# A change to a kernel

A Trainium2 kernel in raw Bass. Each change is traced through the code before it is run; then its result is given, and at the end why.

## The inputs

From the reference program:

~~~python
D_MODEL = 1024
BATCH = 1
SEQ = 256
DEPTH = 2
N_EVEN = (DEPTH + 1) // 2
N_ODD = DEPTH // 2
D_FF = 2816
NORM_EPS = 1e-6
ATTN_HEADS = 8
HEAD_DIM = 64
ATTN_WIDTH = ATTN_HEADS * HEAD_DIM
ROT_DIM = HEAD_DIM // 4
ROPE_THETA = 500000.0
MOBA_BLOCK = 256
MOBA_TOPK = 3
MOBA_Q_CHUNK = 32
LRU_WIDTH = 512
LRU_HEADS = 8
LRU_HEAD_DIM = LRU_WIDTH // LRU_HEADS
LRU_CONV = 4
LRU_C = 8.0
AB_IN = 3 * ATTN_WIDTH + 2 * LRU_WIDTH
AB_OUT = ATTN_WIDTH + LRU_WIDTH
SC_WIDTH = D_MODEL
SC_CONV = 3
D_MIX = D_MODEL
S5_WIDTH = D_MIX // 2
S5_GROUP_CH = 16
S5_GROUPS = S5_WIDTH // S5_GROUP_CH
S5_STATE = 64
S5_CHUNK = 128
GLA_WIDTH = D_MIX - S5_WIDTH
GLA_HEADS = 4
GLA_DK = GLA_WIDTH // 2
GLA_HEAD_K = GLA_DK // GLA_HEADS
GLA_HEAD_V = GLA_WIDTH // GLA_HEADS
GLA_GATE_RANK = 16
GLA_GATE_TAU = 16.0
GLA_CHUNK = 64
IN_SPLITS = (S5_WIDTH, S5_WIDTH + GLA_DK, S5_WIDTH + 2 * GLA_DK, S5_WIDTH + 2 * GLA_DK + GLA_WIDTH, S5_WIDTH + 2 * GLA_DK + 2 * GLA_WIDTH)
N_EXPERTS = 8
def setup_inputs(seed=0):
    out = dict(first_inputs(seed))
    for name, value in second_inputs(seed + 1).items():
        if name != "x":
            out[name + "_2"] = value
    return out
def setup_inputs(seed=0):
    import zlib
    import numpy as np
    out = dict(_drawn_inputs(seed))
    spreads = {}
    factors = {'lru_gate_a_b': 7.186,
     'lru_gate_x_b': 7.593,
     'mod_b_2': 3.749,
     's5_lam_re_2': 64.0,
     's5_lam_im_2': 29.344,
     's5_log_dt_2': 32.472,
     's5_b_re_2': 33.512,
     's5_b_im_2': 43.824,
     's5_c_re_2': 46.816,
     's5_c_im_2': 40.544,
     's5_b_glu_2': 51.32,
     'gla_b_alpha_2': 8.0,
     'gla_head_gain_2': 5.431,
     'moe_b_router_2': 4.804,
     'ln_ffn_b_2': 3.464}
    for name, (base, spread) in spreads.items():
        noise = np.random.default_rng([zlib.crc32(name.encode()), seed]).standard_normal(out[name].shape)
        drawn = base * np.exp(spread * noise) if base else spread * noise
        out[name] = jnp.asarray(drawn.astype(out[name].dtype))
    for name, factor in factors.items():
        out[name] = (out[name] * factor).astype(out[name].dtype)
    return out
~~~

## The kernel

This version passes the check below. Parts that the changes do not touch are left out, as marked.

~~~python
from contextlib import ExitStack
import numpy as np
import concourse.bass as bass
from concourse import mybir
F32 = mybir.dt.float32
F32R = mybir.dt.float32r
I32 = mybir.dt.int32
ALU = mybir.AluOpType
ACT = mybir.ActivationFunctionType
AX = mybir.AxisListType
P = 128
S = 256
NT = S // P
D = 1024
KD = D // P
# ... lines 16 to 19 left out
NE = 8
BLK = 1024
EPS = 1e-6
LN_EPS = 1e-5
ALPHA = 4.0 ** 0.25
# ... lines 25 to 34 stand in the diff
FSTART = [0]
for kind, n in SUBS:
    FSTART.append(FSTART[-1] + (n if kind in ("ffn", "moe") else 0))
COLS = {}
_at = 0
for name, n in [("c", KD), ("norm_pre", 6 * KD), ("conv_w", 16), ("conv_b", 4), ("ga_b", 4),
                ("gx_b", 4), ("lam", 4), ("c_conv", 3 * KD), ("mod_b", 96), ("s5_d", 8),
# ... lines 42 to 45 left out
CONST = {}
# ... lines 47 to 52 left out
class Chain:
    def __init__(self, eng, sem):
        self.eng, self.sem, self.n, self.reg = eng, sem, 0, 0
    def link(self, ins):
        self.n += 1
        ins.then_inc(self.sem, 1)
        self.eng.wait_ge(self.sem, self.reg + self.n)
def ge(eng, sm, n, dyn=0):
    if not isinstance(dyn, int):
        eng.wait_ge(sm, dyn + n)
    elif n + dyn > 0:
        eng.wait_ge(sm, n + dyn)
def program(nc, A, out):
    with ExitStack() as ctx:
        def sb(name, shape, dt=F32):
            return ctx.enter_context(nc.sbuf_tensor(name, shape, dt))
        def sem(name):
            return ctx.enter_context(nc.semaphore(name))
        raw_gu = [sb(f"raw_gu{i}", [P, 2 * BLK]) for i in range(2)]
        raw_d = [sb(f"raw_d{i}", [P, BLK]) for i in range(2)]
        wh_gu = [sb(f"wh_gu{i}", [P, 2, KD, P], F32R) for i in range(2)]
        wl_gu = [sb(f"wl_gu{i}", [P, 2, KD, P], F32R) for i in range(2)]
        wh_d = [sb(f"wh_d{i}", [P, BLK], F32R) for i in range(2)]
        wl_d = [sb(f"wl_d{i}", [P, BLK], F32R) for i in range(2)]
        X = sb("residual", [P, NT, D])
        XH, XL = sb("xT_hi", [P, KD, S], F32R), sb("xT_lo", [P, KD, S], F32R)
        MH, ML = sb("mixT_hi", [P, KD, S], F32R), sb("mixT_lo", [P, KD, S], F32R)
        ROW = sb("rows", [P, 3 * D])
        cst = sb("const", [P, NCONST])
# ... lines 82 to 88 stand in the diff
        s5i = sb("s5i", [P, 32], I32)
        wau = sb("w_alpha", [16, S])
        RW = sb("router_w", [P, KD, NE])
        scr = sb("scratch", [P, 16384])
        PA = ctx.enter_context(nc.psum_tensor("acc", [P, 4, 512], F32))
        PB = ctx.enter_context(nc.psum_tensor("work", [P, 4, 512], F32))
        def C(name, i=0, n=1):
            return col[:, COLS[name][0] + i:COLS[name][0] + i + n]
# ... lines 97 to 99 left out
        ones, eps_rms, eps_ln = (small[:, i:i + 1] for i in range(3))
        ss, rs, mu, nmu = (small[:, 8 + 2 * i:10 + 2 * i] for i in range(4))
        lru_k, lru_t = small[:, 16:20], [small[:, 20 + 4 * i:24 + 4 * i] for i in range(5)]
        c_act = small[:, 40:48]
        smax, nmax, ssum, srec = (small[:, 48 + 4 * i:52 + 4 * i] for i in range(4))
        gss, grs = small[:, 64:72], small[:, 72:80]
        rt = [small[:, 80 + 16 * i:96 + 16 * i].rearrange("p (t e) -> p t e", t=NT) for i in range(8)]
        rt1 = [small[:, 208 + 2 * i:210 + 2 * i] for i in range(6)]
        def view(at, n):
            return scr[:, at:at + n]
        XN = view(0, 2048).rearrange("p (t d) -> p t d", t=NT)
        XTF = view(2048, 2048).rearrange("p (k s) -> p k s", k=KD)
        TMP = view(2048, 2048).rearrange("p (t d) -> p t d", t=NT)
        SG = [view(4096 + 256 * i, 256) for i in range(2)]
        HF = [view(4608 + 256 * i, 256) for i in range(2)]
        ACC = view(5120, 2048).rearrange("p (t d) -> p t d", t=NT)
# ... lines 116 to 121 stand in the diff
        PR = [view(5136 + 384 * i, 384) for i in range(2)]
        PT = [view(5904 + 384 * i, 384) for i in range(2)]
        XC, RR, II, AA, TH, UU = (view(6672 + 1024 * i, 1024) for i in range(6))
        ROT = view(12816, 2048).rearrange("p (k s) -> p k s", k=8)
        LGW = ROW[:, 1024:2048].rearrange("p (g t m) -> p g t m", g=2, t=4)
        CXT = [view(256 * i, 256) for i in range(2)]
        CM = [view(512 + 258 * i, 258) for i in range(2)]
        CY = [view(1100 + 256 * i, 256) for i in range(2)]
        UT = view(0, 1024).rearrange("p (k s) -> p k s", k=4)
        QG, KG = view(1024, 512), view(1536, 512)
        AL = view(2048, 256)
        VG = view(2304, 1024).rearrange("p (t d) -> p t d", t=NT)
        GO = view(3328, 1024).rearrange("p (t d) -> p t d", t=NT)
        BT, DF, QS, KS = (view(4352 + 512 * i, 512) for i in range(4))
        MT = view(6400, 1024)
        LT = view(7424, 512)
        GJ = view(7936, 128)
        SC = ROW[:, 0:1536].rearrange("p (w h i) -> p w h i", w=3, h=4)
        OG = ROW[:, 1536:2560].rearrange("p (t d) -> p t d", t=NT)
        HG = ROW[:, 2560:3072]
        SBM = [view(1024 + 512 * i, 512).rearrange("p (c t m) -> p c t m", c=2, t=2) for i in range(2)]
        W = view(2048, 1024).rearrange("p (c t s) -> p c t s", c=2, t=2)
        PP = [view(3072 + 512 * i, 512) for i in range(4)]
        YT = view(5120, 1024).rearrange("p (k s) -> p k s", k=4)
        CRAW = view(6144, 1024).rearrange("p (c t h) -> p c t h", c=2, t=16)
        CS = ROW[:, 0:1536].rearrange("p (c t h) -> p c t h", c=3, t=16)
        GL = view(2048, 1024).rearrange("p (k s) -> p k s", k=4)
        cols_in, consts_in, x_in, router_in = (sem(n) for n in ("cols_in", "consts_in", "x_in", "router_in"))
        gain_in, lruw_in, ln_in, headgain_in, alphaw_in = (
            sem(n) for n in ("gain_in", "lruw_in", "ln_in", "headgain_in", "alphaw_in"))
        s5b_in, s5c_in = [sem(f"s5b_in{i}") for i in range(2)], sem("s5c_in")
        gu_landed = [sem(f"gu_landed{i}") for i in range(2)]
        d_landed = [sem(f"d_landed{i}") for i in range(2)]
# ... lines 155 to 163 stand in the diff
        t_evac = sem("t_evac")
        mix_h, mix_l = sem("mix_h"), sem("mix_l")
        gt_ps = sem("gt_ps")
        a = {n: sem("ab_" + n) for n in (
            "v_sb", "rot", "roped", "scores", "masked", "nmax", "exp", "probs", "pT", "pT_sb", "av",
            "conv", "gates", "sig", "la", "ea", "neg", "root", "rec", "gelu")}
        c_x, c_y = sem("c_x_copied"), sem("c_y")
        g = {n: sem("gla_" + n) for n in (
            "vg_sb", "z", "zabs", "zexp", "diff", "exp", "qks", "scores", "masked", "o", "sq",
            "root", "gout", "og", "oT")}
        s = {n: sem("s5_" + n) for n in (
            "table", "c_ready", "bu", "bu_used", "prod", "y", "ysum", "gelu", "yh", "yl", "sig", "gated")}
        logits, route_d, route_e, moe_acc, out_done = (
            sem(n) for n in ("logits", "route_d", "route_e", "moe_acc", "out_done"))
        T_OF = {"ab": 16, "mix2": 9}
        TSTART = [0]
        for kind, _ in SUBS:
            TSTART.append(TSTART[-1] + T_OF.get(kind, 0))
        MIXES = {"ab": 5, "c": 8, "mix2": 3}
# ... lines 183 to 188 stand in the diff
        def c_bank(n, i):
            return (PA if n % 2 else PB)[:, i, 0:S]
        block = ctx.enter_context(nc.Block())
        @block.sync
        def _(sp):
            sp.dma_start(col[:, :], A["cols"]).then_inc(cols_in, 16)
            sp.dma_start(cst[:, :], A["consts"]).then_inc(consts_in, 16)
            def load(n, dyn=0):
                k = n % 2
                ge(sp, gu_lo, n - 1, dyn)
# ... lines 199 to 207 stand in the diff
            if NU % 2:
                load(NU - 1)
            sp.wait_ge(x_done, len(SUBS))
            sp.dma_start(out.rearrange("(t p) d -> p t d", p=P), X[:, :, :]).then_inc(out_done, 16)
            sp.wait_ge(out_done, 16)
        @block.scalar
        def _(act):
            def hi_gu(n, dyn=0):
                k = n % 2
                act.wait_ge(gu_landed[k], dyn * 8 + 16 * (n // 2 + 1))
                ge(act, gu_used, n - 1, dyn)
                act.activation(wh_gu[k][:, :, :, :].rearrange("p a k n -> p (a k n)"), raw_gu[k][:, :],
                               ACT.Copy).then_inc(gu_hi, 1)
            def hi_d(n, dyn=0):
                k = n % 2
                act.wait_ge(d_landed[k], dyn * 8 + 16 * (n // 2 + 1))
                ge(act, d_used, n - 1, dyn)
                act.activation(wh_d[k][:, :], raw_d[k][:, :], ACT.Copy).then_inc(d_hi, 1)
            def hi(n, dyn=0):
                hi_gu(n, dyn)
                hi_d(n, dyn)
            sums = [0]
            def squares(t, src, bias=None):
                ge(act, sq_done, sums[0])
                act.activation(JUNK, src, ACT.Square, accum_out=ss[:, t:t + 1],
                               **({} if bias is None else {"bias": bias})).then_inc(sq_done, 1)
                sums[0] += 1
            def root(eps):
                act.wait_ge(sq_done, sums[0])
                act.activation(rs, ss, ACT.Sqrt, bias=eps, scale=1.0 / D).then_inc(root_done, 1)
            def pre(b):
                if b < SECOND:
                    if b == 0:
                        act.wait_ge(x_in, 16)
                        act.wait_ge(small_ready, 1)
                    else:
                        act.wait_ge(x_done, b)
                    for t in range(NT):
                        squares(t, X[:, t, :])
# ... lines 247 to 250 left out
            def post(b):
                if b < SECOND:
                    act.wait_ge(d_used, START[b + 1])
                    for t in range(NT):
                        squares(t, tile2(PA[:, 2 * t:2 * t + 2, :]))
                    root(eps_rms)
                else:
                    act.wait_ge(mean_done, b - SECOND + 1)
                    for t in range(NT):
# ... lines 260 to 272 stand in the diff
                U = START[b]
                for u in range(7):
                    hi(U + u + 1)
                for h in range(NH):
                    act.wait_ge(a["nmax"], h + 1)
                    for q, (at, n) in enumerate(((0, P), (P, S))):
                        m = 2 * (h % 2) + q
                        act.activation(PR[h % 2][:, at:at + n], PR[h % 2][:, at:at + n], ACT.Exp,
# ... lines 281 to 286 left out
                for gate, (dst, bias) in enumerate(((RR, "ga_b"), (II, "gx_b"))):
                    for t in range(4):
                        act.wait_ge(a["gates"], 4 * gate + t + 1)
                        ps = (PB if gate == 0 else PA)[:, t, 0:S]
                        act.activation(dst[:, t * S:(t + 1) * S], ps, ACT.Sigmoid, bias=C(bias, t)).then_inc(a["sig"], 1)
# ... lines 292 to 299 left out
                for u in range(7, 10):
                    hi(U + u + 1)
            def cmix(b):
                U = START[b]
                for n in range(8):
                    hi(U + n + 1)
                    act.wait_ge(d_used, U + n + 1)
# ... lines 307 to 309 left out
                for u in range(8, 11):
                    hi(U + u + 1)
            def mix2(b):
                U, n = START[b], (b - SECOND) // 2
                for u in range(6):
                    hi(U + u + 1)
# ... lines 316 to 318 left out
                act.activation(LT, LT, ACT.Ln, bias=ones).then_inc(g["zexp"], 1)
# ... lines 320 to 323 left out
                for t in range(NT):
                    for h in range(4):
                        ge(act, g["sq"], 8 * n + 4 * t + h)
# ... lines 327 to 338 left out
                hi(U + 7)
                for t in range(4):
                    act.wait_ge(gu_used if t < 2 else d_used, U + 7)
                    act.activation(GL[:, t, :], PB[:, t, 0:S], ACT.Sigmoid, bias=C("glu_b", 4 * n + t)).then_inc(s["sig"], 1)
                act.wait_ge(s["gated"], n + 1)
                mix_hi(MH[:, 0:4, :], GL)
                for u in range(7, 10):
                    hi(U + u + 1)
            def moe(b):
                act.wait_ge(route_d, 1)
                act.activation(rt1[3], rt1[2], ACT.Exp).then_inc(route_e, 1)
                with act.Fori(0, NE) as e:
                    ffn(START[b], e * NF2, NF2)
            act.wait_ge(cols_in, 16)
            act.activation(c_act, C("c", 0, KD), ACT.Silu).then_inc(c_act_done, 1)
            act.activation(s5p[:, 0, :], C("ldt", 0, 32), ACT.Exp).then_inc(par_exp, 1)
            act.activation(lru_t[0], C("lam", 0, 4), ACT.Exp, scale=-1.0).then_inc(par_exp, 1)
            act.wait_ge(par_angle, 1)
            act.activation(s5p[:, 8, :], s5p[:, 1, :], ACT.Exp).then_inc(par_trig, 1)
            act.activation(s5p[:, 9, :], s5p[:, 1, :], ACT.Tanh, scale=0.5).then_inc(par_trig, 1)
            act.activation(s5p[:, 10, :], s5p[:, 5, :], ACT.Sin).then_inc(par_trig, 1)
            act.activation(s5p[:, 11, :], s5p[:, 6, :], ACT.Sin).then_inc(par_trig, 1)
# ... lines 361 to 371 stand in the diff
                    ffn(START[b], 0, nf)
                elif kind == "ab":
                    ab(b)
                elif kind == "c":
# ... lines 376 to 382 left out
        def _(dve):
            chain = Chain(dve, dve_step)
            link = chain.link
            TT, TS, STT = dve.tensor_tensor, dve.tensor_scalar, dve.scalar_tensor_tensor
            def lo_gu(n, dyn=0):
                k = n % 2
                ge(dve, gu_hi, n + 1, dyn)
                wh, wl = (w[k][:, :, :, :].rearrange("p a k n -> p (a k n)") for w in (wh_gu, wl_gu))
                TT(wl, raw_gu[k][:, :], wh.bitcast(F32), ALU.subtract).then_inc(gu_lo, 1)
            def lo_d(n, dyn=0):
                k = n % 2
                ge(dve, d_hi, n + 1, dyn)
                TT(wl_d[k][:, :], raw_d[k][:, :], wh_d[k][:, :].bitcast(F32), ALU.subtract).then_inc(d_lo, 1)
            def lo(n, dyn=0):
                lo_gu(n, dyn)
                lo_d(n, dyn)
            def parameters():
                dve.memset(ones, 1.0)
# ... lines 401 to 411 stand in the diff
                dve.wait_ge(par_exp, 2)
                TT(q(1), re, q(0), ALU.mult)
                link(TT(q(2), im, q(0), ALU.mult))
                link(TS(s5i[:, :], q(2), 1.0 / (2 * np.pi), None, ALU.mult))
# ... lines 416 to 419 left out
                link(TS(q(5), q(4), 3.1415925, -3.1415925, ALU.min, ALU.max))
                link(STT(q(7), q(5), -1.0, q(5), ALU.mult, ALU.max))
                link(TS(lru_t[1], lru_t[0], 1.0, None, ALU.add))
                TS(q(6), q(7), -1.0, float(np.pi / 2), ALU.mult, ALU.add).then_inc(par_angle, 1)
                dve.wait_ge(par_trig, 6)
                link(STT(q(13), q(8), 1.0, q(9), ALU.add, ALU.mult))
                link(TS(q(14), q(13), 1.0, None, ALU.add))
# ... lines 427 to 439 left out
                link(TT(q(23), q(23), q(24), ALU.subtract))
# ... lines 441 to 443 left out
                link(TS(d_, w_, -1.0, None, ALU.add))
                link(TS(one_, d_, 0.0, None, ALU.is_equal))
                link(TT(d_, d_, one_, ALU.add))
                link(dve.reciprocal(d_, d_))
                link(TT(ln_, ln_, one_, ALU.add))
# ... lines 449 to 475 stand in the diff
                dve.wait_ge(root_done, roots[0])
                link(dve.reciprocal(rs, rs))
            def pre(b):
                if b < SECOND:
                    rstd()
                    for t in range(NT):
                        last = TS(XN[:, t, :], X[:, t, :], rs[:, t:t + 1], None, ALU.mult)
                    last.then_inc(xn_done, 1)
                m = 48 * ((b - SECOND) // 2) + 24 * (b % 2)
                for j in range(4):
                    dve.wait_ge(xt_ps, 4 * b + j + 1)
                    for k in (2 * j, 2 * j + 1):
                        src = PB[:, j, (k % 2) * S:(k % 2 + 1) * S]
                        if b < SECOND:
                            last = TS(XTF[:, k, :], src, C("norm_pre", 8 * b + k), None, ALU.mult)
                        else:
                            last = TS(XTF[:, k, :], src, modT[:, m + 8 + k:m + 9 + k], modT[:, m + k:m + k + 1],
                                      ALU.mult, ALU.add)
                    last.then_inc(xt_f, 1)
                for j in range(4):
                    dve.wait_ge(xt_h, 4 * b + j + 1)
                    TT(XL[:, 2 * j:2 * j + 2, :], XTF[:, 2 * j:2 * j + 2, :],
                       XH[:, 2 * j:2 * j + 2, :].bitcast(F32), ALU.subtract).then_inc(xt_l, 1)
                dve.wait_ge(xt_l, 4 * (b + 1))
            def post(b):
                if b < SECOND:
# ... lines 502 to 507 left out
                    for t in range(NT):
                        last = STT(X[:, t, :], TMP[:, t, :], 1.0 if b in (1, 4) else 0.5, X[:, t, :],
# ... lines 510 to 515 left out
                link(TS(ROW[:, 0:D], tile2(PB[:, 2:4, :]), 1.0, None, ALU.add))
                if moe_sum:
                    dve.wait_ge(moe_acc, NE + 1)
                else:
                    dve.wait_ge(d_used, START[b + 1])
# ... lines 521 to 524 left out
                for t in range(NT):
                    last = STT(TMP[:, t, :], X[:, t, :], ALPHA, TMP[:, t, :], ALU.mult, ALU.add,
                               accum_out=mu[:, t:t + 1])
                link(last)
                TS(nmu, mu, -1.0 / D, None, ALU.mult).then_inc(mean_done, 1)
                dve.wait_ge(mean_done, n + 1)
                rstd()
                for t in range(NT):
                    last = TS(X[:, t, :], TMP[:, t, :], nmu[:, t:t + 1], rs[:, t:t + 1], ALU.add, ALU.mult)
# ... lines 534 to 541 left out
            def ffn(n0, dyn, nf, f0, fdyn):
                steps, reg = chain.n, chain.reg
                with dve.Fori(0, nf // 2) as j:
                    at, chain.n, chain.reg = dyn + j * 2, steps, reg + j * 4
                    for r, n in enumerate((n0, n0 + 1)):
# ... lines 547 to 551 left out
                        TT(HL[k][:, :], HF[k], HH[k][:, :].bitcast(F32), ALU.subtract).then_inc(h_ready, 1)
# ... lines 553 to 555 left out
            def mix_lo(dst, src, hi_part):
                mixed[0] += 1
                dve.wait_ge(mix_h, mixed[0])
                TT(dst, src, hi_part.bitcast(F32), ALU.subtract).then_inc(mix_l, 1)
            def product(n, part):
                dve.wait_ge(d_used if part == 2 else gu_used, n + 1)
            def evac(b, i, copy, n, part):
                product(n, part)
                copy(PB[:, (TSTART[b] + i) % 4, 0:S]).then_inc(t_evac, 1)
            def to(dst):
                return lambda ps: dve.tensor_copy(dst, ps)
            def ab(b):
# ... lines 568 to 586 left out
                for t in range(4):
# ... lines 588 to 591 left out
                    STT(xc, LX[:, t, 4:260], C("conv_w", 12 + t), xc, ALU.mult, ALU.add).then_inc(a["conv"], 1)
                for h in range(NH):
# ... lines 594 to 601 left out
                    TS(nmax[:, m:m + 2], smax[:, m:m + 2], -1.0, None, ALU.mult).then_inc(a["nmax"], 1)
# ... lines 603 to 605 left out
                    TS(PR[k][:, P:3 * P], PR[k][:, P:3 * P], srec[:, m + 1:m + 2], None, ALU.mult).then_inc(a["probs"], 1)
# ... lines 607 to 646 left out
            def gla(b):
# ... lines 648 to 675 left out
                def masked(level, item, pair):
                    m = ident.unsqueeze(1) if level is None else masks[:, level:level + 1, :]
                    m = m.broadcast_to([P, 4, P])
                    dst = SC[:, 0:2] if item == 0 else MT.rearrange("p (w h i) -> p w h i", w=2, h=4)
# ... lines 680 to 684 left out
                for j, w in enumerate((P,) + LEVELS):
# ... lines 686 to 689 left out
                    TT(df[:, :, 1, :], bt[:, :, 1, :], ref, ALU.subtract).then_inc(g["diff"], 1)
                    TT(df[:, :, 0, :], ref, bt[:, :, 0, :], ALU.subtract).then_inc(g["diff"], 1)
# ... lines 692 to 717 left out
            def s5(b):
# ... lines 719 to 735 left out
                for r in range(8):
# ... lines 737 to 749 left out
                    for c in range(2):
                        for t in range(2):
                            at = 16 * n + 2 * r + t
                            last = dve.tensor_tensor_scan(W[:, c, t, :], s5p[:, 14, at:at + 1].broadcast_to([P, S]),
# ... lines 754 to 763 left out
                TT(XL[:, 0:4, :], YT, XH[:, 0:4, :].bitcast(F32), ALU.subtract).then_inc(s["yl"], 1)
                lo(U + 7)
# ... lines 766 to 768 left out
                for u in range(7, 10):
                    lo(U + u + 1)
            def moe(b):
# ... lines 772 to 778 left out
                def largest(m, one_hot):
                    link(dve.reduce_max(m, L, AX.X))
                    link(TT(key, L, over(m), ALU.is_equal))
                    link(TT(key, key, w8, ALU.mult))
                    link(dve.reduce_max(w2, key, AX.X))
                    link(TT(one_hot, key, over(w2), ALU.is_equal))
                largest(m1, oh1)
                link(TS(tmp, oh1, -1.0, 1.0, ALU.mult, ALU.add))
# ... lines 787 to 789 left out
                TT(d, m2, m1, ALU.subtract).then_inc(route_d, 1)
                dve.wait_ge(route_e, 1)
                link(TS(w2, ed, 1.0, None, ALU.add))
# ... lines 793 to 799 left out
                steps = chain.n
                with dve.Fori(0, NE) as e:
                    chain.n, chain.reg = steps, e * (2 * NF2)
                    ffn(START[b], e * NF2, NF2, FSTART[b], e * NF2)
                    dve.wait_ge(d_used, e * NF2 + (START[b] + NF2))
                    for t in range(NT):
                        last = STT(ACC[:, t, :], tile2(PA[:, 2 * t:2 * t + 2, :]), comb[:, t, bass.ds(e, 1)],
                                   ACC[:, t, :], ALU.mult, ALU.add)
                    last.then_inc(moe_acc, 1)
# ... lines 809 to 819 stand in the diff
                    cmix(b)
                elif kind == "mix2":
                    gla(b)
                    s5(b)
                else:
# ... lines 825 to 827 left out
        def _(pool):
# ... lines 829 to 831 left out
            def table(n):
# ... lines 833 to 839 left out
                while w < S:
# ... lines 841 to 846 left out
                    link(TT(re1, re1, et, ALU.subtract))
# ... lines 848 to 850 left out
                    w *= 2
                    if w < S:
                        TT(t0, pw[:, 0], pw[:, 0], ALU.mult)
                        link(TT(t1, pw[:, 1], pw[:, 1], ALU.mult))
                        link(TT(pw[:, 1], pw[:, 0], pw[:, 1], ALU.mult))
# ... lines 856 to 861 stand in the diff
            for b, (kind, _) in enumerate(SUBS):
                if b < SECOND:
                    if b:
                        pool.wait_ge(x_done, b)
# ... lines 866 to 872 stand in the diff
                n = (b - SECOND) // 2
                pool.wait_ge(x_done, b)
                if kind == "mix2":
                    pool.dma_start(HG, A["head_gain"][n:n + 1, :].broadcast_to([P, 512])).then_inc(headgain_in, 16)
                    pool.dma_start(wau[:, :], A["w_alpha"][n]).then_inc(alphaw_in, 16)
# ... lines 878 to 884 left out
                    pool.dma_start(CRAW, A["s5_c"][n]).then_inc(s5c_in, 16)
                    for r in range(8):
                        if r >= 2:
                            pool.wait_ge(s["bu"], 8 * n + r - 1)
                        pool.dma_start(SBM[r % 2], A["s5_b"][n, r]).then_inc(s5b_in[r % 2], 16)
                    pool.wait_ge(s["y"], 8 * (n + 1))
                pool.dma_start(ROW[:, D:2 * D], A["ln_g"][b - SECOND:b - SECOND + 1, :].broadcast_to([P, D])).then_inc(ln_in, 16)
                pool.dma_start(ROW[:, 2 * D:3 * D], A["ln_b"][b - SECOND:b - SECOND + 1, :].broadcast_to([P, D])).then_inc(ln_in, 16)
# ... lines 893 to 895 left out
        def _(pe):
# ... lines 897 to 900 left out
            def gu_block(n, half, out_, mh, ml, ks=KD):
                k_ = n % 2
                for k in range(ks):
                    last = mm3(out_, (wh_gu[k_][:, half, k, :], wl_gu[k_][:, half, k, :]),
                               (mh[:, k, :], ml[:, k, :]), k == 0, k == ks - 1)
                return last
            def d_block(n, out_, mh, ml):
                k_ = n % 2
                wh, wl = (w[k_][:, :].rearrange("p (k n) -> p k n", k=KD) for w in (wh_d, wl_d))
                for k in range(KD):
                    last = mm3(out_, (wh[:, k, :], wl[:, k, :]), (mh[:, k, :], ml[:, k, :]), k == 0, k == KD - 1)
                return last
# ... lines 913 to 924 left out
            def pre(b):
                if b < SECOND:
                    pe.wait_ge(xn_done, b + 1)
                else:
# ... lines 929 to 935 stand in the diff
                        for t in range(NT):
                            at = (k % 2) * S + t * P
                            last = pe.transpose(PB[:, j, at:at + P], src[:, t, k * P:(k + 1) * P], ident)
                    last.then_inc(xt_ps, 1)
                pe.wait_ge(xt_l, 4 * (b + 1))
            def gate_rows(b):
                m = 48 * ((b - SECOND) // 2) + 24 * (b % 2) + 16
                for k in range(KD):
                    last = pe.matmul(PB[:, 2 + k // 4, (k % 4) * P:(k % 4 + 1) * P],
                                     modT[:, m + k:m + k + 1].broadcast_to([P, P]), ident, start=True, stop=True)
                last.then_inc(gt_ps, 1)
            def gate_up(n, dyn=0):
                ge(pe, gu_lo, n + 1, dyn)
                gu_block(n, 0, PB[:, n % 2, 0:S], XH, XL)
                gu_block(n, 1, PB[:, n % 2, S:2 * S], XH, XL).then_inc(gu_used, 1)
            def down(n, dyn, f, fdyn, start, stop):
# ... lines 952 to 957 stand in the diff
                down(n0, dyn, f0, fdyn, True, False)
                with pe.Fori(0, nf // 2 - 1) as j:
# ... lines 960 to 965 stand in the diff
                last = parts[0](n, 0)
                if parts[1]:
                    last = parts[1](n, 1)
                last.then_inc(gu_used, 1)
                pe.wait_ge(d_lo, n + 1)
                parts[2](n, 2).then_inc(d_used, 1)
            count = [0]
            def T(n, part):
# ... lines 974 to 978 left out
                return gu_block(n, part, ps, XH, XL) if part < 2 else d_block(n, ps, XH, XL)
            def wide(bank, kk):
                def block_(n, part):
                    wh, wl = (w.rearrange("p (k n) -> p k n", k=2) for w in flat(n, part))
                    for k in range(2):
                        for t in range(NT):
                            m = slice(t * P, (t + 1) * P)
# ... lines 986 to 989 left out
            def rows(k, lhs):
                return lambda n, part: row_block(n, part, lhs(k), k == 0, k == KD - 1)
            def mix(k):
                return MH[:, k, :], ML[:, k, :]
            def project(b, first):
                pe.wait_ge(mix_l, MSTART[b + 1])
                r = [rows(k, mix) for k in range(KD)]
# ... lines 997 to 999 left out
            def ab(b):
                U = START[b]
# ... lines 1002 to 1016 left out
                def scores(h):
                    if h >= 2:
                        pe.wait_ge(a["masked"], h - 1)
                    q, t = slice(64 * (h % 2), 64 * (h % 2) + 64), h // 2
# ... lines 1021 to 1060 left out
            def mix2(b):
# ... lines 1062 to 1074 left out
                def pair_scores(q, k, pair):
                    for t in range(2):
                        for h in range(4):
                            hp, tok = slice(64 * (h % 2), 64 * (h % 2) + 64), (h // 2) * S + t * P
                            at = (2 * t + h // 2) * P
# ... lines 1080 to 1084 left out
                for j in range(8):
# ... lines 1086 to 1090 left out
                    for h in range(4):
                        hp, tok = slice(64 * (h % 2), 64 * (h % 2) + 64), (h // 2) * S
                        at = (h // 2) * P
# ... lines 1094 to 1098 left out
                for h in range(4):
                    v0, v1 = (VG[:, t, h * P:(h + 1) * P] for t in range(2))
                    o = slice(h * P, (h + 1) * P)
# ... lines 1102 to 1135 left out
                def glu(j):
                    def block_(n_, part):
                        wh, wl = (w.rearrange("p (k n) -> p k n", k=4) for w in flat(n_, part))
                        for c in range(2):
                            m = slice(c * P, (c + 1) * P)
# ... lines 1141 to 1147 left out
            def moe(b):
                for t in range(NT):
                    for k in range(KD):
                        last = pe.matmul(PB[:, 2, 8 * t:8 * t + 8], XTF[:, k, t * P:(t + 1) * P], RW[:, k, :],
                                         start=k == 0, stop=k == KD - 1)
                last.then_inc(logits, 1)
# ... lines 1154 to 1172 stand in the diff
                    pe.wait_ge(router_in, 48)
                if kind == "ffn":
                    ffn(START[b], 0, nf, FSTART[b], 0)
                elif kind == "ab":
                    ab(b)
# ... lines 1178 to 1185 left out
def kernel(**inputs):
    import concourse.bacc as bacc
    from concourse.bass_utils import run_bass_kernel_spmd
    I = {k: np.asarray(v) for k, v in inputs.items()}
    w_gu = np.zeros((NU, P, 2, BLK), np.float32)
    w_d = np.zeros((NU, P, BLK), np.float32)
    def put(n, part, block):
        if part == 2:
            w_d[n] = block
        else:
            w_gu[n, :, part] = block
    def tcol(w, j):
        c = w[:, j * P:(j + 1) * P]
        if c.shape[1] < P:
            c = np.pad(c, ((0, 0), (0, P - c.shape[1])))
        return c.reshape(KD, P, P).transpose(1, 0, 2).reshape(P, BLK)
    def wide(w, i):
        return w[2 * i * P:(2 * i + 2) * P].reshape(2, P, 512).transpose(1, 0, 2).reshape(P, BLK)
    def rows(w, k):
        return w[k * P:(k + 1) * P]
    def put_ffn(n, wg, wu, wd):
        for f in range(wg.shape[1] // P):
            put(n + f, 0, tcol(wg, f))
            put(n + f, 1, tcol(wu, f))
            put(n + f, 2, rows(wd, f))
    def put_list(n, blocks):
# ... lines 1212 to 1221 stand in the diff
    v = w[:, 1024:1536]
    out3 = lambda o: [rows(o, k) for k in range(7)] + [None, rows(o, 7)]
    put_list(START[1], [tcol(w, j) for j in range(8)] + [wide(v, i) for i in range(4)]
             + [tcol(w, j) for j in range(12, 19)] + [None, tcol(w, 19)] + out3(o))
    w = I["c_w_in"][0]
    put_list(START[4], [tcol(w, 8 * i + j) for j in range(8) for i in range(3)] + out3(I["c_w_out"][0]))
    for l, b in ((0, 6), (1, 8)):
        w, glu = I["w_in_2"][l], I["s5_w_glu_2"][l]
        u, q, k, v, go, al = np.split(w, [512, 768, 1024, 1536, 2048], axis=1)
        gb = [glu[:, 256 * j:256 * j + 256].reshape(4, P, 256).transpose(1, 0, 2).reshape(P, BLK) for j in range(2)]
        put_list(START[b], [tcol(q, 0), tcol(q, 1), tcol(k, 0), tcol(k, 1), tcol(al, 0)]
                 + [wide(v, i) for i in range(4)] + [wide(go, i) for i in range(4)]
                 + [tcol(u, 0), tcol(u, 1), tcol(u, 2), None, tcol(u, 3), gb[0], None, gb[1]] + out3(I["w_out_2"][l]))
    put_ffn(START[7], I["ffn_w_gate_2"][0], I["ffn_w_up_2"][0], I["ffn_w_down_2"][0])
    for e in range(NE):
        put_ffn(START[9] + e * NF2, I["moe_w_gate_2"][0, e], I["moe_w_up_2"][0, e], I["moe_w_down_2"][0, e])
    def cols(x):
        return np.asarray(x, np.float32).reshape(-1, P).T
    parts = {
        "c": cols(I["c_2"][0]), "norm_pre": cols(I["norm_pre"]), "conv_w": cols(I["lru_conv_w"][0]),
        "conv_b": cols(I["lru_conv_b"][0]), "ga_b": cols(I["lru_gate_a_b"]), "gx_b": cols(I["lru_gate_x_b"]),
        "lam": cols(I["lru_lambda"][0]), "c_conv": cols(I["c_conv_w"][0]), "mod_b": cols(I["mod_b_2"]),
        "s5_d": cols(I["s5_d_2"]), "glu_b": cols(I["s5_b_glu_2"]), "alpha_b": cols(I["gla_b_alpha_2"]),
        "re": cols(I["s5_lam_re_2"]), "im": cols(I["s5_lam_im_2"]),
        "ldt": cols(np.repeat(I["s5_log_dt_2"].reshape(-1), 64)),
    }
    col = np.concatenate([parts[n] for n in COLS], axis=1)
    assert col.shape == (P, NCOL)
    half = 8
    inv = 500000.0 ** (-np.arange(0, 16, 2, dtype=np.float32) / np.float32(16))
    ang = np.arange(S, dtype=np.float32)[:, None] * inv.astype(np.float32)[None, :]
    cos, sin, rot = np.ones((P, S), np.float32), np.zeros((P, S), np.float32), np.zeros((P, P), np.float32)
    for base in (0, HD):
        for i in range(half):
            cos[base + i] = cos[base + half + i] = np.cos(ang[:, i])
            sin[base + i] = sin[base + half + i] = np.sin(ang[:, i])
            rot[base + half + i, base + i] = -1.0
            rot[base + i, base + half + i] = 1.0
    i, j = np.arange(P)[:, None], np.arange(P)[None, :]
    neg = np.where(j > i, np.float32(-1e30), np.float32(0))
    amask = np.concatenate([neg, np.zeros((P, P), np.float32), neg], axis=1)
    key, query = i, j
    lm = [((key // (2 * w) == query // (2 * w)) & (key % (2 * w) < w) & (query % (2 * w) >= w)) for w in LEVELS]
    tables = {"ident": np.eye(P), "amask": amask, "cos": cos, "sin": sin, "rot": rot,
              "lmask": np.concatenate(lm, axis=1)}
    consts = np.concatenate([tables[n].astype(np.float32) for n in CONST], axis=1)
    assert consts.shape == (P, NCONST)
    gates = np.zeros((P, 2, 4, P), np.float32)
    for gi, name in enumerate(("lru_gate_a_w", "lru_gate_x_w")):
        for h in range(8):
            r = slice(64 * (h % 2), 64 * (h % 2) + 64)
            gates[r, gi, h // 2, r] = I[name][0, h]
    s5_b = np.zeros((2, 8, P, 2, 2, P), np.float32)
    s5_c = np.zeros((2, P, 2, 16, 32), np.float32)
    for l in range(2):
        for c, (nb, ncm) in enumerate((("s5_b_re_2", "s5_c_re_2"), ("s5_b_im_2", "s5_c_im_2"))):
            for gr in range(32):
                st, half_ = gr // 2, gr % 2
                ch = 16 * gr % P
# ... lines 1281 to 1287 stand in the diff
        "ln_b": np.stack([I["ln_mix_b_2"], I["ln_ffn_b_2"]], 1).reshape(4, D),
        "router_w": I["moe_w_router_2"][0].reshape(KD, P, NE).transpose(1, 0, 2).copy(),
        "router_b": np.ascontiguousarray(np.broadcast_to(I["moe_b_router_2"][0], (P, 2, NE))),
        "first": np.ascontiguousarray(np.broadcast_to(np.arange(NE, 0, -1, dtype=np.float32), (P, 2, NE))),
    }
    arrays = {n: np.ascontiguousarray(x) for n, x in arrays.items()}
# ... lines 1294 to 1299 left out
    return r.results[0]["out"].reshape(1, S, D)
~~~

## The check

Each version is built for the chip and then run in the instruction-level simulator with its race detector on. The run must end, and the outputs must be finite and agree with the reference within bounds. A version can fail by a data race, a semaphore race, a deadlock, NaN or inf, wrong values, a read of memory that it has not written, or a refusal by the build. The simulator fills memory that was never written with NaN and refuses most reads of bytes that still belong to an earlier tile. The race detector takes semaphore waits and drains, with what follows from them, as order. Queue order serves between TensorE's matmuls and transposes, except in the row-tile case below; on another engine it does not order a compute instruction's write after an earlier compute instruction's read, whatever the distance. It also counts as data races, when nothing orders them, two engines on one PSUM bank and 32-partition quadrant, reads included; two matmuls from different row tiles of one tiling mode into one bank and quadrant; and two Pool instructions in which different Q7 cores both read or both write the same 16 partitions, the cores being counted from each operand's start partition. A wait on an engine's compute instruction covers its earlier compute instructions. Most reads of SBUF or PSUM bytes last written under another tensor's name are refused, padding included.

## Change 1, to the kernel above

~~~diff
--- before.py
+++ after.py
@@ -25,10 +25,9 @@
 LRU_C = 8.0
 TWO_PI = (6.28125, 0.0019350051879882812, 3.0199159819567e-07)
 LEVELS = (64, 32, 16, 8, 4, 2, 1)
-MOD_U = 32
 SUBS = [("ffn", NF1), ("ab", 10), ("ffn", NF1), ("ffn", NF1), ("c", 11), ("ffn", NF1),
         ("mix2", 10), ("ffn", NF2), ("mix2", 10), ("moe", NE * NF2)]
-START = [MOD_U]
+START = [0]
 for _, n in SUBS:
     START.append(START[-1] + n)
 NU = START[-1] + 1
@@ -82,7 +81,6 @@
         col = sb("cols", [P, NCOL])
         HH = [sb(f"h_hi{i}", [P, S], F32R) for i in range(2)]
         HL = [sb(f"h_lo{i}", [P, S], F32R) for i in range(2)]
-        CH, CL = sb("c_hi", [P, KD, 2], F32R), sb("c_lo", [P, KD, 2], F32R)
         modT = sb("modT", [P, 96])
         small = sb("small", [P, 256])
         s5p = sb("s5p", [P, 27, 32])
@@ -116,6 +114,8 @@
         JUNK = view(7168, 1024)
         E = view(8192, 8192).rearrange("p (c t s) -> p c t s", c=2, t=16)
         ET = view(5120, 2048)
+        MACC = view(8192, 4096)
+        MW = [view(12288 + 1024 * i, 1024) for i in range(3)]
         QK = view(0, 2048).rearrange("p (k s) -> p k s", k=8)
         LX = view(2048, 1040).rearrange("p (k s) -> p k s", k=4)
         LG, VA = view(3088, 1024), view(4112, 1024).rearrange("p (t d) -> p t d", t=NT)
@@ -155,9 +155,10 @@
         gu_hi, d_hi, gu_lo, d_lo = sem("gu_hi"), sem("d_hi"), sem("gu_lo"), sem("d_lo")
         gu_used, d_used = sem("gu_used"), sem("d_used")
         dve_step, pool_step = sem("dve_step"), sem("pool_step")
-        small_ready, c_act_done, c_ready = sem("small_ready"), sem("c_act_done"), sem("c_ready")
+        small_ready, c_act_done = sem("small_ready"), sem("c_act_done")
         par_exp, par_angle, par_trig, par_ready = (sem("par_" + n) for n in ("exp", "angle", "trig", "ready"))
-        mod_evac, mod_ready = sem("mod_evac"), sem("mod_ready")
+        mod_in = [sem(f"mod_in{i}") for i in range(3)]
+        mod_term, mod_sums, mod_cols, mod_ready = (sem("mod_" + n) for n in ("term", "sums", "cols", "ready"))
         silu_done, h_ready = sem("silu_done"), sem("h_ready")
         sq_done, root_done, x_done, mean_done = (sem(n) for n in ("sq_done", "root_done", "x_done", "mean_done"))
         xn_done, xt_ps, xt_f, xt_h, xt_l = (sem(n) for n in ("xn_done", "xt_ps", "xt_f", "xt_h", "xt_l"))
@@ -183,6 +184,8 @@
         MSTART = [0]
         for kind, _ in SUBS:
             MSTART.append(MSTART[-1] + MIXES.get(kind, 0))
+        MOD_AT = [0, 2, 3]
+        MOD_START = [START[b] for b in MOD_AT]
         SECOND = 6
         def tile2(x):
             return x.rearrange("p a b -> p (a b)")
@@ -199,9 +202,9 @@
                 sp.dma_start(raw_gu[k][:, :], A["w_gu"][dyn + n]).then_inc(gu_landed[k], 16)
                 ge(sp, d_lo, n - 1, dyn)
                 sp.dma_start(raw_d[k][:, :], A["w_d"][dyn + n]).then_inc(d_landed[k], 16)
+            sp.dma_start(X[:, :, :], A["x"].rearrange("(t p) d -> p t d", p=P)).then_inc(x_in, 16)
             load(0)
             load(1)
-            sp.dma_start(X[:, :, :], A["x"].rearrange("(t p) d -> p t d", p=P)).then_inc(x_in, 16)
             with sp.Fori(0, (NU - 2) // 2) as j:
                 load(2, j * 2)
                 load(3, j * 2)
@@ -260,13 +263,16 @@
                         squares(t, TMP[:, t, :], nmu[:, t:t + 1])
                     root(eps_ln)
             def ffn(n0, dyn, nf):
-                with act.Fori(0, nf // 2) as j:
-                    at = dyn + j * 2
+                def steps(at):
                     for n in (n0, n0 + 1):
                         hi_gu(n + 1, at)
-                        act.wait_ge(gu_used, at + (n + 1))
+                        ge(act, gu_used, n + 1, at)
                         act.activation(SG[n % 2], PB[:, n % 2, 0:S], ACT.Silu).then_inc(silu_done, 1)
                         hi_d(n + 1, at)
+                if n0 == 0:
+                    steps(0)
+                with act.Fori(1 if n0 == 0 else 0, nf // 2) as j:
+                    steps(dyn + j * 2)
             def mix_hi(dst, src):
                 act.activation(dst, src, ACT.Copy).then_inc(mix_h, 1)
             def ab(b):
@@ -361,11 +367,6 @@
             act.activation(s5p[:, 12, :], s5p[:, 5, :], ACT.Sin, scale=0.5).then_inc(par_trig, 1)
             act.activation(lru_t[2], lru_t[1], ACT.Ln).then_inc(par_trig, 1)
             hi(0)
-            hi(1)
-            with act.Fori(0, MOD_U // 2 - 1) as j:
-                hi(2, j * 2)
-                hi(3, j * 2)
-            hi(MOD_U)
             for b, (kind, nf) in enumerate(SUBS):
                 pre(b)
                 if kind == "ffn":
@@ -401,11 +402,6 @@
                 dve.memset(eps_rms, EPS)
                 dve.memset(eps_ln, LN_EPS).then_inc(small_ready, 1)
                 dve.wait_ge(cols_in, 16)
-                dve.wait_ge(c_act_done, 1)
-                dve.tensor_copy(CH[:, :, 0], c_act)
-                link(dve.tensor_copy(CH[:, :, 1], c_act))
-                TT(CL[:, :, 0], c_act, CH[:, :, 0].bitcast(F32), ALU.subtract).then_inc(c_ready, 1)
-                TT(CL[:, :, 1], c_act, CH[:, :, 1].bitcast(F32), ALU.subtract).then_inc(c_ready, 1)
                 def q(i):
                     return s5p[:, i, :]
                 re, im = C("re", 0, 32), C("im", 0, 32)
@@ -449,27 +445,16 @@
                 link(TT(d_, d_, ln_, ALU.mult))
                 link(TT(d_, d_, e_, ALU.mult))
                 TS(lru_k, d_, -LRU_C, None, ALU.mult).then_inc(par_ready, 1)
-            def modulation():
-                def evac(n, dyn=0):
-                    ge(dve, d_used, n + 1, dyn)
-                    src = PB[:, n % 2, 0:6].rearrange("p (j two) -> p j two", two=2)[:, :, 0]
-                    dst = modT[:, 3 * n:3 * n + 3] if isinstance(dyn, int) else modT[:, bass.ds(dyn * 3 + 3 * n, 3)]
-                    dve.tensor_copy(dst, src).then_inc(mod_evac, 1)
-                lo(0)
-                lo(1)
-                evac(0)
-                with dve.Fori(0, MOD_U // 2 - 1) as j:
-                    for n in (1, 2):
-                        lo(n + 1, j * 2)
-                        evac(n, j * 2)
-                lo(MOD_U)
-                evac(MOD_U - 1)
-                dve.wait_ge(mod_evac, MOD_U)
-                link(TT(modT[:, :], modT[:, :], C("mod_b", 0, 96), ALU.add))
-                for at in (8, 32, 56, 80):
-                    last = TS(modT[:, at:at + 8], modT[:, at:at + 8], 1.0, None, ALU.add)
-                last.then_inc(mod_ready, 1)
-                dve.wait_ge(mod_ready, 1)
+            def modulation(i):
+                v = slice(32 * i, 32 * i + 32)
+                dve.wait_ge(mod_cols, i + 1)
+                TT(modT[:, v], PB[:, 2, 0:32], C("mod_b", 32 * i, 32), ALU.add).then_inc(mod_ready, 1)
+                if i == 2:
+                    dve.wait_ge(mod_ready, 3)
+                    for at in (8, 32, 56, 80):
+                        last = TS(modT[:, at:at + 8], modT[:, at:at + 8], 1.0, None, ALU.add)
+                    last.then_inc(mod_ready, 1)
+                    dve.wait_ge(mod_ready, 4)
             roots = [0]
             def rstd():
                 roots[0] += 1
@@ -809,11 +794,13 @@
                     dve.wait_ge(moe_acc, e + 2)
                 chain.n, chain.reg = steps + 2 * NF2 * NE, 0
             parameters()
-            modulation()
+            lo(0)
             for b, (kind, nf) in enumerate(SUBS):
                 pre(b)
                 if kind == "ffn":
                     ffn(START[b], 0, nf, FSTART[b], 0)
+                    if b in MOD_AT:
+                        modulation(MOD_AT.index(b))
                 elif kind == "ab":
                     ab(b)
                 elif kind == "c":
@@ -856,6 +843,28 @@
                         TT(pw[:, 0], t0, t1, ALU.subtract)
                         link(TT(pw[:, 1], pw[:, 1], pw[:, 1], ALU.add))
                 pool.memset(small[:, 6:7], 0.0).then_inc(s["table"], 1)
+            def modulation(i):
+                if i == 0:
+                    pool.wait_ge(c_act_done, 1)
+                def load(n, dyn=0):
+                    if i or n >= 3:
+                        ge(pool, mod_term, 32 * i + n - 2, dyn)
+                    pool.dma_start(MW[n % 3], A["w_mod"][dyn + (32 * i + n)]).then_inc(mod_in[n % 3], 16)
+                loads = [11, 11, 10]
+                for n in range(3):
+                    load(n)
+                for n in range(32):
+                    acc, c = MACC[:, (n // 8) * BLK:(n // 8 + 1) * BLK], c_act[:, n % 8:n % 8 + 1]
+                    pool.wait_ge(mod_in[n % 3], 16 * (loads[n % 3] * i + n // 3 + 1))
+                    if n % 8 == 0:
+                        pool.tensor_scalar(acc, MW[n % 3], c, None, ALU.mult).then_inc(mod_term, 1)
+                    else:
+                        link(pool.tensor_scalar(MW[n % 3], MW[n % 3], c, None, ALU.mult))
+                        TT(acc, acc, MW[n % 3], ALU.add).then_inc(mod_term, 1)
+                    pool.wait_ge(mod_term, 32 * i + n + 1)
+                    if n + 3 < 32:
+                        load(n + 3)
+                pool.memset(small[:, 7:8], 0.0).then_inc(mod_sums, 1)
             pool.dma_start(rt[6], A["router_b"]).then_inc(router_in, 16)
             pool.dma_start(rt[7], A["first"]).then_inc(router_in, 16)
             pool.dma_start(RW[:, :, :], A["router_w"]).then_inc(router_in, 16)
@@ -866,7 +875,9 @@
                     pool.dma_start(ROW[:, 0:D], A["norm_post"][b:b + 1, :].broadcast_to([P, D])).then_inc(gain_in, 16)
                     if b == 0:
                         pool.dma_start(LGW, A["lru_gates"]).then_inc(lruw_in, 16)
-                    if b == 2:
+                    if b in MOD_AT:
+                        modulation(MOD_AT.index(b))
+                    if b == 5:
                         pool.wait_ge(par_ready, 1)
                         table(0)
                     continue
@@ -929,7 +940,6 @@
                     pe.wait_ge(x_done, b)
                 if b == 0:
                     pe.wait_ge(consts_in, 16)
-                    pe.wait_ge(mod_evac, MOD_U)
                 src = XN if b < SECOND else X
                 for j in range(4):
                     for k in (2 * j, 2 * j + 1):
@@ -952,6 +962,11 @@
                 ge(pe, d_lo, n + 1, dyn)
                 ge(pe, h_ready, f + 1, fdyn)
                 row_block(n, 2, (HH[n % 2], HL[n % 2]), start, stop).then_inc(d_used, 1)
+            def mod_columns(i):
+                pe.wait_ge(mod_sums, i + 1)
+                for k in range(32):
+                    last = pe.matmul(PB[:, 2, k:k + 1], MACC[:, k * P:(k + 1) * P], ones, start=True, stop=True)
+                last.then_inc(mod_cols, 1)
             def ffn(n0, dyn, nf, f0, fdyn):
                 gate_up(n0, dyn)
                 gate_up(n0 + 1, dyn)
@@ -960,6 +975,8 @@
                     for r in (2, 3):
                         gate_up(n0 + r, dyn + j * 2)
                         down(n0 + r - 1, dyn + j * 2, f0 + r - 1, fdyn + j * 2, False, False)
+                if n0 in MOD_START:
+                    mod_columns(MOD_START.index(n0))
                 down(n0 + nf - 1, dyn, f0 + nf - 1, fdyn, False, True)
             def unit(n, parts):
                 pe.wait_ge(gu_lo, n + 1)
@@ -1154,19 +1171,6 @@
                 with pe.Fori(0, NE) as e:
                     pe.wait_ge(moe_acc, e + 1)
                     ffn(START[b], e * NF2, NF2, FSTART[b], e * NF2)
-            pe.wait_ge(c_ready, 2)
-            def mod_unit(n, dyn=0):
-                ge(pe, mod_evac, n - 1, dyn)
-                ge(pe, gu_lo, n + 1, dyn)
-                gu_block(n, 0, PB[:, n % 2, 0:2], CH, CL)
-                gu_block(n, 1, PB[:, n % 2, 2:4], CH, CL).then_inc(gu_used, 1)
-                ge(pe, d_lo, n + 1, dyn)
-                d_block(n, PB[:, n % 2, 4:6], CH, CL).then_inc(d_used, 1)
-            mod_unit(0)
-            mod_unit(1)
-            with pe.Fori(0, MOD_U // 2 - 1) as j:
-                mod_unit(2, j * 2)
-                mod_unit(3, j * 2)
             for b, (kind, nf) in enumerate(SUBS):
                 pre(b)
                 if b == len(SUBS) - 1:
@@ -1212,10 +1216,7 @@
         for i, blk in enumerate(blocks):
             if blk is not None:
                 put(n + i // 3, i % 3, blk)
-    for l in range(2):
-        for j in range(48):
-            i = 48 * l + j
-            put(i // 3, i % 3, tcol(I["mod_w_2"][l], j))
+    w_mod = I["mod_w_2"].reshape(2, KD, P, 6, BLK).transpose(0, 3, 1, 2, 4).reshape(96, P, BLK)
     for b, l, name in ((0, 0, "ffn1"), (2, 0, "ffn2"), (3, 1, "ffn1"), (5, 1, "ffn2")):
         put_ffn(START[b], I[name + "_w_gate"][l], I[name + "_w_up"][l], I[name + "_w_down"][l])
     w, o = I["ab_w_in"][0], I["ab_w_out"][0]
@@ -1281,7 +1282,7 @@
                 s5_b[l, st // 2, ch:ch + 16, c, st % 2, 64 * half_:64 * half_ + 64] = I[nb][l, gr].T
                 s5_c[l, 64 * half_:64 * half_ + 64, c, st, 16 * half_:16 * half_ + 16] = I[ncm][l, gr].T
     arrays = {
-        "w_gu": w_gu.reshape(NU, P, 2 * BLK), "w_d": w_d, "cols": np.ascontiguousarray(col), "consts": consts,
+        "w_gu": w_gu.reshape(NU, P, 2 * BLK), "w_d": w_d, "w_mod": w_mod, "cols": np.ascontiguousarray(col), "consts": consts,
         "x": I["x"][0], "norm_post": I["norm_post"].reshape(6, D), "lru_gates": gates,
         "head_gain": I["gla_head_gain_2"], "w_alpha": I["gla_w_alpha_up_2"], "s5_b": s5_b, "s5_c": s5_c,
         "ln_g": np.stack([I["ln_mix_g_2"], I["ln_ffn_g_2"]], 1).reshape(4, D),
~~~

### Trace

1. Hunks in order.
 - `MOD_U` goes and `START=[0]`, so all START values fall by 32 and NU shrinks by 32.
 - `CH`, `CL` are removed.
 - `MACC = view(8192, 4096)` and `MW` at 12288, 13312, 14336 (1024 each) are added in `scr`.
 - Semaphores: `c_ready` and `mod_evac` go; `mod_in[3]`, `mod_term`, `mod_sums`, `mod_cols` come.
 - `MOD_AT=[0,2,3]` and `MOD_START` are added.
 - SP loads X before the weights.
 - ScalarE `ffn` peels its first trip when `n0 == 0`, and the warm-up `hi` calls go, leaving `hi(0)`.
 - VectorE: the `CH`/`CL` build goes, `modulation(i)` is per part, and `lo(0)` replaces the old warm-up.
 - Pool: `modulation(i)` is added, and `table(0)` moves from b==2 to b==5.
 - TensorE: the `mod_evac` wait goes, `mod_columns` is added, and `mod_unit` goes.
 - Host: `w_mod` is added.

2. Unit stream. NF1 = 2816/128 = 22 if the FFN width is D_FF. SP does load(0), load(1), then the pair loop. ScalarE does `hi(0)`, then `ffn(0)` handles hi(1), hi(2) per pair. Semaphore `gu_landed[k]` at hi_gu(1): k=1, wait 16. In the loop, `dyn*8` with dyn = 2j gives 16j, which is consistent.

3. Why the peel? `hi_gu(n+1, at)` with n=0, at=0 calls `ge(act, gu_used, 0, at)`. With a register it would emit `wait_ge(sem, reg+0)`, which is trivially true; with int 0 it emits nothing. For n0=0, n=0, j=0, the wait on `gu_used` n-1 = hi_gu(1) gives n-1=0. No negative values arise: hi_gu(1) is the smallest. The peel leaves `act.Fori(1, nf//2)` with at = dyn+2j, j from 1: 2, 4, and so on. That covers the same trips. For moe, `n0` = START[9], nonzero, so no peel.

4. Does VectorE's or TensorE's ffn have similar issues at n0 = 0? TensorE does `gate_up(0,0)`, `gate_up(1,0)`, `down(0)`, then `Fori(0, 10)` with gate_up(2, 2j). `gate_up(n)` waits gu_lo ≥ n+1. PB bank n%2 reuse must wait for `h_ready`, which `down(n-1)` and earlier supply: gate_up(2) into bank 0 follows gate_up(1) on TensorE, while VectorE and ScalarE must have read bank 0 of unit 0. `down(0)` waits `h_ready` ≥ 1 before gate_up(2), so that closes it. VectorE's loop at n0=0 has left-out lines 547 to 551; it presumably contains `lo(n+1, at)` and a silu wait. With n=0 every `ge` it can reach is ≥ 1 + dyn for lo. An HL reuse wait of the form `d_used, n-1`, if the loop has one, would be n-1 = -1 with a register at j=0. Whether there is such a wait is unseen.

5. Would that be a fault? In the old version n0 was at least 32, so d_used counts were positive; now, if such a wait is there, n = 0 or 1 gives `ge(dve, d_used, n-1, at)` = wait for reg-1 at j=0, a negative target. On ScalarE the author peeled the loop. In ScalarE's own trip `hi_gu(1)` asks gu_used ≥ 0 and `hi_d(1)` d_used ≥ 0, neither negative; SG[n%2] shows no reuse wait. On VectorE, HH/HL[k] for unit n was last read by down(n-2), so a wait on d_used ≥ n-1 is natural. Such a line, if there is one, is left out and unchanged by the diff, so it cannot be judged. SP's `load` uses `ge(sp, gu_lo, n-1, dyn)` with n ≥ 2 in the loop, positive.

6. Is the peel needed for ordering then? The wait `dyn + n` with n=0 is trivially met, so the peel is at least harmless: the int case drops only a wait for 0.

7. Scratch overlap of MACC/MW (8192 to 15360). During b=0, 2, 3 (ffn), users are XN 0–2048, XTF 2048–4096, SG 4096–4608, HF 4608–5120, TMP 2048–4096, JUNK 7168–8192, ACC 5120–7168 (moe). None reach 8192. `E` (8192–16384) is written by `table(0)`, now at b==5 after the last modulation (b=3). Sub-block 1 (ab) uses XC.. from 6672 to 12816 and ROT to 14864; these overlap MACC and MW. Of its own views, sub-block 4 (c) uses only 0–1612 by name.

8. Order of MACC against ab. Part 0 at b=0: MACC is read by TensorE `mod_columns(0)` before the last `down` of sub-block 0, so x_done ≥ 1 follows it. ab writes come after x_done 1. Part 1 at b=2: Pool waits `x_done ≥ 2`, after which ab has finished: its XC, ROT readers feed the mix whose product feeds post(1). TensorE's XC reads precede. Pool's writes come after x_done 2, by semaphore chain. Part 2 at b=3: x_done ≥ 3 covers mod_columns(1) reads of MACC, since mod_columns(1) precedes the last `down`, which d_used and post(2) wait for.

9. Old `E` reader question: moving `table(0)` to b=5. Table uses ET 5120–7168, E, and presumably `pw`. At b=5 (ffn) Pool has waited `x_done ≥ 5`; sub-block 5 uses 0–5120 and JUNK 7168–8192. Of the views listed in step 7 for ffn, ET 5120–7168 clashes only with ACC. In the old version table(0) at b=2 left E live through b=4 and 5; b=5 is likewise an ffn. Readers at b=6 wait `s["table"]`, and its count is unchanged.

10. Names: `scr` is one tensor, so the other-name refusal does not arise.

11. Pool loads in `modulation(0)`. load(0..2) with i=0, n<3 needs no wait. MW is fresh, so there is no earlier reader. n=0: wait mod_in[0] ≥ 16; multiply into acc, mod_term 1; wait mod_term ≥ 1; load(3) requires `ge(pool, mod_term, 32*0+3-2=1)`. Good. n=1: waits mod_in[1] ≥ 16; in-place multiply linked; add; mod_term 2; load(4) waits mod_term ≥ 2. n=31: k=1, count per part: slot 0 holds n=0,3..30 (11), slot 1 holds 1..31 (11), slot 2 holds 2..29 (10). `loads` is right. At n=31: 16*(10+1)=176. Part 1 at n=0: 16*(11+0+1)=192. Right.
 Part 1 load(0): mod_term ≥ 32*1+0-2 = 30; slot 0 was last used by n=30, whose term is number 31. Is 30 too low? Pool itself waited mod_term ≥ 32 at the end of part 0, so it is ordered. mod_in has one DMA in flight per semaphore, since slot reuse waits the term.

12. `link` on Pool: `link` here belongs to the Pool chain on `pool_step`; the lines 829 to 831 that define it are left out, but `table` uses `link` and `TT` in the same block, so both exist. `table` is a nested function using `n`; `modulation` is separate. Is the chain's count in static code? Yes.

13. Pool operand legality. `tensor_scalar(acc, MW, c, None, mult)` with c a [P,1] fp32 SBUF slice; `c_act` is in `small` columns 40–48, written by ScalarE with c_act_done; Pool waits it at i=0. Memset of small[:,7:8]: who uses column 7? `ones, eps_rms, eps_ln` are 0 to 2; ss starts at 8; column 6 is the existing table memset. Column 7 shows no other user in the printed lines.
 Pool instructions here all cover 128 partitions, so each core touches its own 16. `pool.memset` increments mod_sums after the last wait on mod_term. Consecutive memsets of column 7 across parts are write after write on the same engine, same partitions. Between parts lie waits: part 1's many mod_term waits complete after the memset, and a wait on a Pool compute instruction covers its earlier compute instructions.

14. `acc` first term per chunk overwrites MACC after mod_columns(i-1) reads (step 8). The add `TT(acc, acc, MW, add)` follows a link wait, and the earlier acc write was waited through mod_term.

15. Host layout. w_mod index = l*48 + chunk*8 + k over 96: reshape(2, KD, P, 6, BLK) of mod_w_2 [2, 1024, 6144], transpose to (l, chunk 6, k, P, BLK). Row index (l*6+chunk)*8+k. Part i covers 32 rows = 4 chunks. Chunk n//8, k = n%8. Output acc[p, col] = sum_k c[k*128+p] * W. Sum over partitions by matmul with ones gives the result. MACC has 4*1024 columns = 32 blocks of 128; block k gives modT column 32*i+k. Old: modT column 48l+j for tcol j. Global column = (4i + k//8)*8 + k%8 = 32i+k, and 48l+j = (6l + chunk)*8 + j%8. They agree.

16. `mod_columns` matmul: lhsT = MACC[:, 128 cols] fp32, rhs = ones [P,1] fp32, out PB[:,2,k] [128,1]. fp32 matmul is used elsewhere (router, gate_rows). `ones` is written by VectorE memset with small_ready; does TensorE wait it? TensorE has waited xn_done ≥ 1, which VectorE sent later than the memset (and a wait on a compute instruction covers that engine's earlier compute instructions). Good.

17. PB bank 2 conflicts at ffn. gate_up uses PB banks 0 and 1; PA accumulates. `pre` used PB bank 0..3 for xt, and VectorE's reads are covered by `pe.wait_ge(xt_l, 4(b+1))`. VectorE's `modulation` reads PB bank 2 after mod_cols ≥ i+1. Next writer of bank 2 is pre(b+1) transposes j=2, which wait xn_done or x_done after VectorE's post(b); xn_done b+2 is sent by VectorE after the modulation read. TensorE, after the mod_columns, runs `down` to PA only. T_OF for ab uses PB banks later. Each matmul has start=True and its own column, single matmul, so clearing bits is harmless.

18. Deadlock. TensorE waits mod_sums before the last down; Pool produces it during sub-block b. Pool at b=0: its gain load into ROW, then modulation. Before it, rt, RW DMA, no waits. At b=2 Pool waits x_done ≥ 2, ROW, then modulates. Does VectorE or ScalarE hold Pool? No: Pool waits only DMA and itself. VectorE ffn ends its loop needing silu for the last unit only; then waits mod_cols. `lo(n+1)` of the last trip needs hi(n+1), which needs gu_used n and d_used n = n0+nf-1: hi_d for unit n0+22 waits `d_used ≥ n0+21`, that is units up to n0+20; the last down pending is unit n0+21. Available from the loop's down: r=3, j=9: unit n0+20. Good. VectorE HL use at unit 21 needs at most d_used 20.
 SP's weight stream has no direct wait on Pool.

19. VectorE hunks: `TT(modT[:, v], PB[:,2,0:32], C(...))` has one PSUM input. At i=2 waits mod_ready ≥ 3, then TS on columns, inc to 4, waits 4. Readers of modT: b ≥ 6 on VectorE and TensorE `gate_rows` with modT; order through x_done after post(3). C("mod_b") has 96 columns. Old waits on mod_ready elsewhere in the printed lines: none; c_ready: `s["c_ready"]` is separate. A TensorE `mod_ready` wait in a hidden line would be ≥ 1, weaker but safe after sub-block 3. All 96 columns are written by parts 0 to 2.

20. `parameters()` still contains `re, im` etc. and no `c_act_done` wait; `c_act` is now read only by Pool, and no VectorE write depends on it. `lo(0)` waits gu_hi 1 from ScalarE's `hi(0)`, issued after par_trig work that needs par_angle; no cycle. VectorE's `parameters` waits par_trig 6; ScalarE provides six activations without lo. Good.
 `pre(0)` on ScalarE waits small_ready and x_in; formerly JUNK, ss ok. TensorE no longer waits mod_evac for PB banks in `pre(0)`: bank use is fresh.

21. TensorE weights: `ones` as rhs with N=1 and fp32: 32 matmuls, M=128, K=128, legal. Timing of semaphore maximums: mod_term reaches 96, mod_in about 528. Pool's DMA `A["w_mod"][dyn + (32*i+n)]` has static index. Is `A` built from `arrays`? The builder lines are left out; `arrays` names "w_mod" and `w_mod` is a numpy reshape made contiguous. SBUF falls by CH/CL, and scr is unchanged.

22. START-dependent code: `down` and `n%2` parity: START even shift of 32 keeps parity. NU parity is unchanged. `load(0)`'s `ge(sp, gu_lo, -1)` drops. Whether VectorE's ffn has the wait of step 5 remains the one open point. Semaphore race with Pool `mod_term` is sole-engine.

23. Weighing. No data race, deadlock or wrong index is found. The riskiest new access is Pool writing MACC over ab's XC..ROT region, closed by `pool.wait_ge(x_done, b)`; next is VectorE's bank 2 read, closed by `mod_cols` and the following xn_done. The remaining doubt is a possible left-out VectorE wait at n0 = 0, whose count may go below zero on the first trip. The forecast is a pass.

Verdict before the run: it passes the check (chance of passing: 70 in 100).

### Result

The version passed the check.

## Why change 1 passed

A near version deadlocked:

~~~text
DeadlockException: Deadlock detected!
simulate(): machine quiescent with 20 timeline(s) still parked — deadlock:
  core 0 I-1019: parked on SemWait { wait: SyncWait { sync_type: semaphore, id: 116, ant_name: Some("gu_hi"), wait_mode: sem_ge_imm, wait_value: Some(1), wait_reg: None }, receive_overhead_ns: 7 }
  core 0 I-108: parked on SemWait { wait: SyncWait { sync_type: semaphore, id: 127, ant_name: Some("par_angle"), wait_mode: sem_ge_imm, wait_value: Some(1), wait_reg: None }, receive_overhead_ns: 8 }
[cut]
~~~

From that version to this one:

~~~diff
--- before.py
+++ after.py
@@ -794,6 +794,6 @@
                     dve.wait_ge(moe_acc, e + 2)
                 chain.n, chain.reg = steps + 2 * NF2 * NE, 0
+            parameters()
             lo(0)
-            parameters()
             for b, (kind, nf) in enumerate(SUBS):
                 pre(b)
~~~

The startup order on VectorE is where the near version broke. VectorE calls `parameters()` and then `lo(0)`. `parameters()` increments `par_angle`, which ScalarE needs at `act.wait_ge(par_angle, 1)`. Only after that wait does ScalarE issue its six `par_trig` activations and then `hi(0)`, which increments `gu_hi`. `lo(0)` waits for `gu_hi` to reach 1 through `ge(dve, gu_hi, n + 1, dyn)`, so its producer is already free to run.

The near version swaps the two calls. VectorE then stops at `gu_hi` ≥ 1 before it has issued the `par_angle` increment, while ScalarE stops at `par_angle` ≥ 1 before `hi(0)`. The message shows exactly these two waits parked: I-1019 on `gu_hi` with value 1, I-108 on `par_angle` with value 1. It names no engines; the code supplies them. The other parked timelines are cut and likely follow from this pair.

The deciding rule comes from the code: each engine runs its own stream in order, so a wait placed ahead of the increment that its producer needs closes a cycle. The Trainium skill's overview supports this: engines run their own instruction streams and synchronise only through semaphores. The kernel before the change kept the same order, since `modulation()`, with `lo(0)` at its head, followed `parameters()`.

The trace in hindsight. Step 20 decided it: it put `lo(0)` behind `hi(0)`, `hi(0)` behind `par_angle`, and counted six `par_trig` increments, which the printed activations match. Step 23 ranked the `MACC` reuse as riskiest, and the near version shows that the call order was at least as fragile.

The following details are false, and none changes the outcome. Step 18 says that Pool waits only for DMA and itself, but `pool.wait_ge(c_act_done, 1)` waits for ScalarE, as step 13 says; that increment is on ScalarE's first activation, before its wait for `par_angle`, so no cycle follows. Step 4 names `down(n-1)`, but `gate_up(n)` is preceded by `down(n-2)`, as its own example of `down(0)` before `gate_up(2)` shows. In step 5 only n = 0 would give reg-1; n = 1 gives reg+0. The recounts hold: loads of 11, 11 and 10 per slot, 176 and 192 in step 11, column 32i+k in step 15, 528 and 96 in step 21.

Steps 4 and 5 rested on left-out VectorE lines, step 9 on a presumed use in the table, step 12 on an unseen definition of `link`, and step 2 on an unprinted NF1. The pass settles the doubt about a negative count at n0 = 0 for the simulator only; on a chip it is not run.

To carry over. When a start-up phase is rewritten, list each engine's first waits and increments in order, and check that no wait precedes the increment on which its own producer depends.
